# A change to a kernel

A Trainium2 kernel in raw Bass. Each change is traced through the code before it is run; then its result is given, and at the end why.

## The inputs

From the reference program:

~~~python
D_MODEL = 1024
BATCH = 1
SEQ = 512
DEPTH = 1
DEC_BATCH = 8
DEC_SEQ = 16
PAST_LEN = 256
CHUNK = 64
Q_BLOCK = 128
EPS = 1e-6
FOX_HEADS = 8
FOX_HEAD_DIM = 64
FOX_WIDTH = FOX_HEADS * FOX_HEAD_DIM
FORGET_BIAS_INIT = 2.0
MLA_HEADS = 8
MLA_NOPE_DIM = 64
MLA_ROPE_DIM = 32
MLA_V_DIM = 64
MLA_Q_LORA = 256
MLA_KV_LORA = 128
MLA_WIDTH = MLA_HEADS * MLA_V_DIM
ROPE_BASE = 10000.0
MIX_WIDTH = FOX_WIDTH + MLA_WIDTH
OFF_FQ = 0
OFF_FK = OFF_FQ + FOX_WIDTH
OFF_FV = OFF_FK + FOX_WIDTH
OFF_FF = OFF_FV + FOX_WIDTH
OFF_CQ = OFF_FF + FOX_HEADS
OFF_CKV = OFF_CQ + MLA_Q_LORA
OFF_KR = OFF_CKV + MLA_KV_LORA
IN_WIDTH = OFF_KR + MLA_ROPE_DIM
PEER_HEADS = 8
PEER_N_KEYS = 128
PEER_EXPERTS = PEER_N_KEYS * PEER_N_KEYS
PEER_KEY_DIM = 256
PEER_HALF = PEER_KEY_DIM // 2
PEER_TOPK = 16
PEER_TOK_BLOCK = 128
kernel_name = "fox_mla_peer_streaming_step"
F32 = jnp.float32
_drawn_inputs = setup_inputs
def setup_inputs(seed: int = 0) -> dict:
    key = jax.random.key(seed)
    ks = jax.random.split(key, 24)
    n = jax.random.normal
    D = D_MODEL
    return {
        "x_prompt": n(ks[0], (BATCH, SEQ, D), F32),
        "x_sample": n(ks[1], (DEC_BATCH, DEC_SEQ, D), F32),
        "cache_fox_k": n(ks[2], (DEPTH, DEC_BATCH, PAST_LEN, FOX_HEADS, FOX_HEAD_DIM), F32),
        "cache_fox_v": n(ks[3], (DEPTH, DEC_BATCH, PAST_LEN, FOX_HEADS, FOX_HEAD_DIM), F32),
        "cache_fox_logf": jax.nn.log_sigmoid(FORGET_BIAS_INIT + n(ks[4], (DEPTH, DEC_BATCH, PAST_LEN, FOX_HEADS), F32)),
        "cache_mla_ckv": n(ks[5], (DEPTH, DEC_BATCH, PAST_LEN, MLA_KV_LORA), F32),
        "cache_mla_krope": n(ks[6], (DEPTH, DEC_BATCH, PAST_LEN, MLA_ROPE_DIM), F32),
        "g_mix": 1.0 + 0.02 * n(ks[7], (DEPTH, D), F32),
        "w_in": n(ks[8], (DEPTH, D, IN_WIDTH), F32) * D ** -0.5,
        "b_f": FORGET_BIAS_INIT + 0.1 * n(ks[9], (DEPTH, FOX_HEADS), F32),
        "g_q": 1.0 + 0.02 * n(ks[10], (DEPTH, MLA_Q_LORA), F32),
        "w_uq": n(ks[11], (DEPTH, MLA_Q_LORA, MLA_HEADS * (MLA_NOPE_DIM + MLA_ROPE_DIM)), F32) * MLA_Q_LORA ** -0.5,
        "g_kv": 1.0 + 0.02 * n(ks[12], (DEPTH, MLA_KV_LORA), F32),
        "w_ukv": n(ks[13], (DEPTH, MLA_KV_LORA, MLA_HEADS * (MLA_NOPE_DIM + MLA_V_DIM)), F32) * MLA_KV_LORA ** -0.5,
        "w_o": n(ks[14], (DEPTH, MIX_WIDTH, D), F32) * MIX_WIDTH ** -0.5,
        "g_ffn": 1.0 + 0.02 * n(ks[15], (DEPTH, D), F32),
        "w_pq": n(ks[16], (DEPTH, D, PEER_HEADS * PEER_KEY_DIM), F32) * D ** -0.5,
        "peer_sub_keys": n(ks[17], (DEPTH, 2, PEER_HEADS, PEER_N_KEYS, PEER_HALF), F32) * PEER_HALF ** -0.5,
        "peer_u": n(ks[18], (DEPTH, PEER_EXPERTS, D), F32) * D ** -0.5,
        "peer_v": n(ks[19], (DEPTH, PEER_EXPERTS, D), F32) * PEER_HEADS ** -0.5,
        "g_final": 1.0 + 0.02 * n(ks[20], (D,), F32),
    }
def setup_inputs(seed=0):
    import zlib
    import numpy as np
    out = dict(_drawn_inputs(seed))
    spreads = {}
    factors = {'g_mix': 2.823, 'g_q': 6.605, 'g_kv': 3.053, 'g_final': 8.645, 'g_ffn': 5.769}
    for name, (base, spread) in spreads.items():
        noise = np.random.default_rng([zlib.crc32(name.encode()), seed]).standard_normal(out[name].shape)
        drawn = base * np.exp(spread * noise) if base else spread * noise
        out[name] = __import__('jax').numpy.asarray(drawn.astype(out[name].dtype))
    for name, factor in factors.items():
        out[name] = (out[name] * factor).astype(out[name].dtype)
    return out
~~~

## The kernel

This version passes the check below. Parts that the changes do not touch are left out, as marked.

~~~python
from collections import namedtuple
from contextlib import ExitStack
import numpy as np
import concourse.bass as bass
from concourse import mybir
F32 = mybir.dt.float32
F32R = mybir.dt.float32r
BF16 = mybir.dt.bfloat16
U32 = mybir.dt.uint32
ALU = mybir.AluOpType
ACT = mybir.ActivationFunctionType
AX = mybir.AxisListType
P = 128
D = 1024
KD = D // P
SEQ, DB, DS, PAST = 512, 8, 16, 256
TP = SEQ // P
T = TP + 1
NT = T * P
FH, HD = 8, 64
MH, NOPE, ROPE, VD = 8, 64, 32, 64
QL, KVL = 256, 128
L = PAST + DS
R_FF, R_CQ, R_CKV, R_KR = 0, FH, FH + QL, FH + QL + KVL
RW = R_KR + ROPE
FOX_SCALE = float(HD) ** -0.5
MLA_SCALE = float(NOPE + ROPE) ** -0.5
PH, NK, TK = 8, 128, 16
SEL = PH * TK
HALF = TK // 2
CAND = HALF * TK + HALF
EPS = 1e-6
NEG = -1e30
GROUP = 2
TD = 3
NTD = TD * P
TG = T - TD
BLOCKS = NK
PER = 4
STEPS = 2 * PER
GI = SEL // (STEPS * GROUP)
assert TG * GI * STEPS == BLOCKS
CHUNK = 32
CHUNKS = NTD // CHUNK
PART = 8
TURNS = NTD // PART
LAST_ORDER = [*range(TD, T), *range(TD)]
RING = 4
TILES = [(0, 1, 2), (3, 4)]
COUNT = [len(tiles) for tiles in TILES]
PLAN = [(kind, c, i) for kind in ("mla", "fox") for c in range(4) for i in (3, 0, 2, 1)]
FIRST = len(PLAN)
PLAN += [("sample", b, 0) for b in range(DB)]
ALL = len(PLAN)
FOX_START = PLAN.index(("fox", 0, 3))
PAIRS = 8
AT = {
# ... lines 58 to 79 left out
def peer_step_kernel(nc, t_in, t_out):
    def tile(name, shape, dtype=F32, at=None, skip=0):
        return nc.alloc_sbuf_tensor_at(name, shape, dtype, offset=AT[at or name] + skip)
    with ExitStack() as ctx:
        def sem(name):
            return ctx.enter_context(nc.semaphore(name))
# ... lines 86 to 136 left out
        def h_hi(k):
            return h_hi2[k // (KD // 2)][:, k % (KD // 2)]
# ... lines 139 to 165 left out
            def run(block, skip=0):
                at = [skip]
                def cut(name, shape, dtype=F32):
                    t = tile(name + tag, shape, dtype, at=block + tag, skip=at[0])
                    at[0] += -(-4 * int(np.prod(shape[1:])) // 32) * 32
                    return t
                return cut
# ... lines 173 to 187 left out
        GR = [group(0), group(1)]
# ... lines 189 to 219 left out
        spill = nc.dram_tensor("gate_matrix", [P, NK // STEPS, CHUNKS, STEPS * CHUNK], F32, kind="Internal").ap()
        ps = ctx.enter_context(nc.psum_tensor("ps", [P, 8, 512], F32))
# ... lines 222 to 237 left out
        pt_done, pt_copied, pv_done, o_copied = sem("pt_done"), sem("pt_copied"), sem("pv_done"), sem("o_copied")
        lat_copied = sem("lat_copied")
        rows_copied, rows_turned = sem("rows_copied"), sem("rows_turned")
# ... lines 241 to 278 left out
        def keys_of(n):
            kind, _, i = PLAN[n]
            return L if kind == "sample" else (i + 1) * P
        def pair_of(n):
            kind, c, _ = PLAN[n]
            return (kind == "fox") * 4 + c
        def score_bank(n, x):
            return ps[:, (0, 1, 6)[(2 * n + x) % 3] if n < FIRST else 4 + x]
        def turned_bank(n, x):
            return ps[:, 2 + x if n < FIRST else 6 + x]
        def out_cols(n, x):
            return ps[:, 6 + x, 3 * P:4 * P]
        def probabilities(n, x):
            return prob[:, (2 * n + x) % 6] if n < FIRST else probS[:, x]
        def out_banks(t):
            return (0, 2, 0, 0, 2)[t]
        def query_bank(g, h):
            if g == 0:
                return ps[:, 0:2, 0:NTD]
            return ps[:, h % 2, :].rearrange("p (c k) -> p c k", c=2)
        def score_cols(g, h, t, c):
            bank = 2 + t // 2 if g == 0 else 2 + h % 2
            return ps[:, bank, 256 * (t % 2) + c * P:256 * (t % 2) + (c + 1) * P]
        def square_cols(g, h):
            if g == 0:
                return ps[:, 3, 256:256 + COUNT[0]]
            return ps[:, 4 + h % 2, 0:COUNT[1]]
        def flat(x):
            return x[:].rearrange("p s t k -> p (s t) k" if len(x.shape) == 4 else "p s t a b -> p (s t) a b")
        def head_rows(x, pair):
            return [x[:, :, (2 * pair + s) * TK:(2 * pair + s + 1) * TK] for s in range(2)]
# ... lines 310 to 330 left out
        def _(sp):
# ... lines 332 to 341 left out
            ld(selh[0:96], t_in["selh"]).then_inc(c_loaded, 16)
            ld(selb[0:DB * FH], t_in["selb"]).then_inc(c_loaded, 16)
            ld(wk[:], t_in["wk"]).then_inc(wk_loaded, 16)
            for dst, name in ((w_uq, "w_uq"), (w_uk, "w_uk"), (w_uv, "w_uv")):
# ... lines 346 to 365 left out
            def load_rows(g):
                first, n = TILES[g][0] * P, COUNT[g] * P
                ld(GR[g].x2[:], t_in["xr"][first:first + n].rearrange("(t p) c -> p t c", p=P)).then_inc(x2_loaded, 16)
            def load_query_weights(g, h):
                ld(GR[g].wpq[h % 2][:], t_in["wpq"][h]).then_inc(wpq_loaded[h % 2], 16)
            def load_keys(b):
                s = b % 2
                if b >= 2:
                    sp.wait_ge(s_done, 2 * (FIRST + b - 1))
                ld(kTs[:, s, :, 0:PAST], t_in["past_k"][b]).then_inc(keys_in[s], 16)
                ld(ckTs[:, s, 0:PAST], t_in["past_ckvT"][b]).then_inc(keys_in[s], 16)
                ld(krTs[64:96, s, 0:PAST], t_in["past_krT"][b]).then_inc(keys_in[s], 16)
            def load_values(b):
                s = b % 2
                if b >= 2:
                    sp.wait_ge(pv_done, FIRST + b - 1)
                new = slice(SEQ + b * DS, SEQ + (b + 1) * DS)
                ld(vs[:, s], t_in["past_v"][b].rearrange("(j p) c -> p j c", p=P)).then_inc(values_in[s], 16)
                ld(vn[0:DS, s], t_out["fv"][new]).then_inc(values_in[s], 16)
                ld(ckr[:, s], t_in["past_ckv"][b].rearrange("(j p) c -> p j c", p=P)).then_inc(values_in[s], 16)
                ld(ckn[0:DS, s], t_out["ckv"][new]).then_inc(values_in[s], 16)
            def load_out_weights(g, pieces):
                for k in pieces:
                    ld(GR[g].w_o[k][:], t_in["w_o"][:, 2 * k:2 * k + 2]).then_inc(wo_loaded, 16)
# ... lines 390 to 394 left out
            ld(gffn[:], t_in["gffn"]).then_inc(gffn_loaded, 16)
            sp.wait_ge(o_copied, PAIRS)
            ld(iota[:], t_in["iota"]).then_inc(keys_loaded, 16)
            ld(keysT[:], t_in["keysT"]).then_inc(keys_loaded, 16)
# ... lines 399 to 424 left out
            def load_u(block, slot):
                ld(ub[slot][:].rearrange("p k e -> p (k e)"),
                   t_in["peer_uT"][block].rearrange("a p k -> p (a k)")).then_inc(ub_loaded[slot], 16)
            def load_v(block, slot):
                ld(vb[slot][:], t_in["peer_v"][block, :]).then_inc(vb_loaded[slot], 16)
            def load_gates(turn, slot, q):
                cs = slice(q * CHUNKS // 4, (q + 1) * CHUNKS // 4)
                ld(gbuf[:, slot, cs].rearrange("p a c k t -> p (a c k t)"),
                   spill[:, turn, cs, :].rearrange("p a c x -> p (a c x)")).then_inc(gb_loaded, 16)
# ... lines 434 to 466 left out
        def _(pool):
            links = [0]
            def link(ins):
                links[0] += 1
                ins.then_inc(pool_chain, 1)
                pool.wait_ge(pool_chain, links[0])
# ... lines 473 to 487 left out
            nc.gpsimd.tensor_scalar(k_rows[:, :, :, 64:P], ident[mask, mask].unsqueeze(1).unsqueeze(3)
                                    .broadcast_to([TP, MH, TP, 64]), NEG, None, ALU.mult).then_inc(mask_rows, 1)
            pool.wait_ge(mask_rows, 4)
            link(nc.gpsimd.memset(qbd[:], 0.0))
            pool.wait_ge(proj_copied, 23)
            for c in range(4):
                for hh_ in range(2):
                    rows = slice(64 * hh_, 64 * hh_ + 64)
                    nc.gpsimd.tensor_copy(qbd[rows, c, :, hh_, :],
                                          fqS[rows, c, :].rearrange("p (b q) -> p b q", b=DB)).then_inc(qbd_ready, 1)
                    pool.wait_ge(qbd_ready, 2 * c + hh_ + 1)
            decoding = [0, 0]
            def decode(g, oh, index, choices):
                def decode_step(ins):
                    decoding[0] += 1
                    ins.then_inc(decode_chain, 1)
                    pool.wait_ge(decode_chain, decoding[0])
# ... lines 505 to 514 left out
            def second_keys(g, pair):
                decode(g, GR[g].onehot2, GR[g].i16f[:, :, :, 1, :], head_rows(GR[g].e2, pair))
            def first_keys(g, pair):
                decode(g, GR[g].onehot, GR[g].i16f[:, :, :, 0, :], head_rows(GR[g].e1, pair))
            def add_new_keys(b):
                s = b % 2
                new = slice(b * DS, (b + 1) * DS)
                if b >= 2:
                    pool.wait_ge(s_done, 2 * (FIRST + b - 1))
                for i, (dst, src) in enumerate(((kTs[:, s, :, PAST:L], kS[:, :, new]),
                                                (ckTs[:, s, PAST:L], zS[:, 2, new]),
                                                (krTs[64:96, s, PAST:L], zS[64:96, 3, new]))):
                    nc.gpsimd.tensor_copy(dst, src).then_inc(new_keys, 1)
                    pool.wait_ge(new_keys, 3 * b + i + 1)
            def gather(dst, table, slot, e, done):
                nc.gpsimd.indirect_dma_start(
                    out=dst[slot][:, e, :], out_offset=None, in_=t_in[table],
                    in_offset=bass.IndirectOffsetOnAxis(ix[:, slot, e:e + 1], 0),
                    bounds_check=NK * NK - 1, oob_is_err=True).then_inc(done[slot], 16)
            def gather_rows(dst, table, slots, done):
                for s in slots:
                    for e in range(GROUP):
                        gather(dst, table, s, e, done)
            pool.wait_ge(o_copied, PAIRS)
            add_new_keys(0)
            add_new_keys(1)
# ... lines 541 to 578 left out
        def _(act):
            links = [0]
            A = nc.scalar.activation
            def link(ins):
                links[0] += 1
                ins.then_inc(act_chain, 1)
                act.wait_ge(act_chain, links[0])
# ... lines 586 to 650 left out
            for q in range(2):
# ... lines 652 to 654 left out
                A(qps[:, :, 4 * q:4 * q + 4, :].rearrange("p b h q -> p h b q"),
                  ps[:, 4 + q].rearrange("p (h b q) -> p h b q", h=4, b=DB), ACT.Copy).then_inc(qs_ready, 1)
            act.wait_ge(mq_rope, MH)
            A(qrs[64:96].rearrange("p b h q -> p h b q"),
              qmS[64:96].rearrange("p h (b q) -> p h b q", b=DB), ACT.Copy).then_inc(qs_ready, 1)
            def exponentials(n):
                nk = keys_of(n)
                if n >= FIRST:
                    act.wait_ge(pt_done, n)
                elif n >= 3:
                    act.wait_ge(pt_done, n - 2)
                for x in range(2):
                    u = 2 * n + x
                    act.wait_ge(max_ready, u + 1)
                    A(probabilities(n, x)[:, 0:nk], score_bank(n, x)[:, 0:nk], ACT.Exp, bias=stat[:, 0, u % 6:u % 6 + 1],
                      accum_out=stat[:, 1, u % 6:u % 6 + 1]).then_inc(exp_done, 1)
            def copy_transposed(n):
                act.wait_ge(pt_done, n + 1)
                if n >= FIRST:
                    act.wait_ge(pv_done, n)
                    A(probTS[:, :, 0:PAST], ps[:, 6:8, 0:PAST], ACT.Copy)
                    A(probTS[0:DS, :, PAST:PAST + P], ps[0:DS, 6:8, PAST:PAST + P], ACT.Copy).then_inc(pt_copied, 1)
                    return
                if n >= 2:
                    act.wait_ge(pv_done, n - 1)
                nk = keys_of(n)
                A(probT[:, n % 2, :, 0:nk], ps[:, 2:4, 0:nk], ACT.Copy).then_inc(pt_copied, 1)
            def copy_rows(b):
                act.wait_ge(pv_done, FIRST + b + 1)
                if b >= 1:
                    act.wait_ge(rows_turned, b)
                A(rowS[:], out_cols(FIRST + b, 0), ACT.Copy).then_inc(rows_copied, 1)
            def root_norm(t):
                act.wait_ge(ss2_ready, t + 1)
                A(small[:, 45 + t:46 + t], small[:, 40 + t:41 + t], ACT.Sqrt, scale=1.0 / D,
                  bias=eps_col[:, 0:1]).then_inc(rt2_ready, 1)
            def copy_turned(t):
                g, at = (0, t) if t < TD else (1, t - TD)
                for q in range(2):
                    act.wait_ge(h2t_done, 2 * t + q + 1)
                    if g == 0:
                        A(hh[:, 4 * q:4 * q + 4, at * P:(at + 1) * P],
                          ps[:, 4 + q].rearrange("p (c k) -> p c k", c=4), ACT.Copy).then_inc(hh_ready, 1)
                        continue
                    A(GR[g].h2T[:, 4 * q:4 * q + 4, at * P:(at + 1) * P],
                      ps[:, 4 + q].rearrange("p (c k) -> p c k", c=4), ACT.Copy).then_inc(h2t_copied, 1)
            def copy_queries(g, h):
                x = GR[g]
                act.wait_ge(pq_done, PH * g + h + 1)
                act.wait_ge(sc_done, PH * g + h)
                link(A(x.pq[:], query_bank(g, h), ACT.Copy))
                A(x.pq2[:], x.pq[:], ACT.Square).then_inc(pq_copied, 1)
            def copy_scores(g, h):
                x, s = GR[g], h % 2
                act.wait_ge(sc_done, PH * g + h + 1)
                if h >= 2:
                    act.wait_ge(sc_read, PH * g + h - 1)
                cols = x.scb[:, s].rearrange("p t c k -> p (t c k)")
                if g == 0:
                    A(cols[:, 0:512], ps[:, 2], ACT.Copy)
                    A(cols[:, 512:768], ps[:, 3, 0:256], ACT.Copy)
                else:
                    A(cols, ps[:, 2 + s], ACT.Copy)
                A(x.rt[:, s], square_cols(g, h), ACT.Sqrt, scale=1.0 / (2 * P),
                  bias=eps_col[:, 0:1]).then_inc(sc_copied, 1)
            def gap_exponentials(g):
                act.wait_ge(gap_ready, g + 1)
                A(GR[g].gap[:], GR[g].gap[:], ACT.Exp).then_inc(gap_exp, 1)
            def scale_two(k):
                act.wait_ge(asel_ones, k + 1)
                for j in range(PART - 2, PART):
                    tok = k * PART + j
                    ins = A(asel[:, k % RING, j], asel[:, k % RING, j], ACT.Copy, scale=gT[:, tok:tok + 1])
                ins.then_inc(asel_scaled, 1)
            def evict(k):
                c, q = divmod(k, CHUNK // PART)
                if q == 0 and c >= 2:
                    act.wait_ge(g_stored[c % 2], 16 * (c // 2))
                for x in range(2):
                    act.wait_ge(sel_used, 2 * k + x + 1)
                    first = PART * q + 4 * x
                    A(stage[c % 2][:, :, first:first + 4].rearrange("p k t -> p t k"),
                      ps[:, 6 + x].rearrange("p (t k) -> p t k", t=4), ACT.Copy).then_inc(g_copied, 1)
                if q == CHUNK // PART - 1:
                    act.wait_ge(g_copied, 2 * k + 2)
                    nc.scalar.dma_start(spill[:, :, c, :], stage[c % 2][:].rearrange("p (i k) t -> p i (k t)", k=STEPS)).then_inc(g_stored[c % 2], 16)
            for n_ in range(FIRST + 2):
                if n_ < FIRST:
                    exponentials(n_)
                if n_ >= 2:
                    copy_transposed(n_ - 2)
            def round_weights(h, c):
                act.wait_ge(wpq_loaded[h % 2], 16 * (h // 2 + 1))
                if h >= 1:
                    act.wait_ge((wpq_used, pq_done)[c], h)
                feats = slice(c * P, (c + 1) * P)
                A(wpq_hi[:, :, feats], GR[0].wpq[h % 2][:, :, feats], ACT.Copy).then_inc(wpq_rounded, 1)
            for t in TILES[0]:
                if t == 2:
                    round_weights(0, 0)
                    round_weights(0, 1)
                root_norm(t)
                copy_turned(t)
            for h in range(PH):
                if h + 1 < PH:
                    round_weights(h + 1, 0)
                copy_queries(0, h)
                if h + 1 < PH:
                    round_weights(h + 1, 1)
                if h >= 1:
                    copy_transposed(FIRST + h - 1)
                copy_scores(0, h)
                exponentials(FIRST + h)
                if h >= 1:
                    copy_rows(h - 1)
            copy_transposed(ALL - 1)
            copy_rows(DB - 1)
            gap_exponentials(0)
            root_norm(TD)
            root_norm(TD + 1)
            for u, dst in enumerate((gT, i1T, i2T)):
                act.wait_ge(selT_done, u + 1)
                A(dst[:], ps[:, 6 + u % 2, 0:NTD], ACT.Copy).then_inc(selT_copied, 1)
            for stage_, x in later():
                if stage_ == "gates":
                    if x < TURNS:
                        scale_two(x)
                    if x >= 1:
                        evict(x - 1)
                elif stage_ == "normed":
                    copy_turned(x)
                elif stage_ == "queries":
                    copy_queries(1, x)
                elif stage_ == "scores":
                    copy_scores(1, x)
            act.wait_ge(ub_loaded[0], 16)
            A(uh[0][:], ub[0][:], ACT.Copy).then_inc(uh_ready, 1)
            gap_exponentials(1)
            with act.Fori(0, TG) as t:
# ... lines 794 to 821 left out
        def _(pe):
# ... lines 823 to 897 left out
            def scores(n):
                banks = [score_bank(n, x) for x in range(2)]
                if n == 0:
                    pe.wait_ge(mk_copied, 12)
                    pe.wait_ge(kr_copied, MH)
                    pe.wait_ge(mask_rows, 4)
                    pe.wait_ge(qs_ready, 2)
                elif n < FIRST:
                    pe.wait_ge(exp_done, 2 * n - 1)
                elif n == FIRST:
                    pe.wait_ge(h2t_copied, 2 * TD)
                else:
                    pe.wait_ge(exp_done, 2 * n)
                if n == FOX_START:
                    pe.wait_ge(nc_ready, 1)
                kind, c, i = PLAN[n]
                nk = keys_of(n)
                if kind == "mla":
                    for x in range(2):
                        mm(banks[x][:, 0:nk], qm[0:96 + TP, i, 2 * c + x], kmT[0:96 + TP, 2 * c + x, 0:nk],
                           start=True, stop=True).then_inc(s_done, 1)
                    return
                if kind == "fox":
                    for x in range(2):
                        rows = slice(64 * x, 64 * x + 64)
                        mm(banks[x][:, 0:nk], fq[rows, i, c], kT[rows, c, 0:nk], start=True, stop=False)
                    for x in range(2):
                        mm(banks[x][:, 0:nk], selh[0:96, 2 * c + x], nc3[0:96, 0:nk], start=False, stop=False)
                        mm(banks[x][:, i * P:nk], identb, fmask, start=False, stop=True).then_inc(s_done, 1)
                    return
                b, s = c, c % 2
                pe.wait_ge(keys_in[s], 16 * 3 * (b // 2 + 1))
                pe.wait_ge(new_keys, 3 * (b + 1))
                if b == 0:
                    pe.wait_ge(qbd_ready, 8)
                    pe.wait_ge(ncs_ready, 1)
                    pe.wait_ge(qs_ready, 3)
                for c in range(4):
                    mm(banks[0][32 * c:32 * c + 32, 0:L], qbd[:, c, b].rearrange("p h q -> p (h q)"), kTs[:, s, c],
                       start=True, stop=False)
                mm(banks[0][:, 0:L], selb[0:64, b], ncS[0:64], start=False, stop=False)
                mm(banks[0][:, PAST:L], identb, nmask, start=False, stop=True).then_inc(s_done, 1)
                mm(banks[1][:, 0:L], qps[:, b].rearrange("p h q -> p (h q)"), ckTs[:, s], start=True, stop=False)
                mm(banks[1][:, 0:L], qrs[64:96, b].rearrange("p h q -> p (h q)"), krTs[64:96, s],
                   start=False, stop=True).then_inc(s_done, 1)
            def transpose_probabilities(n):
                pe.wait_ge(p_ready, n + 1)
                if n >= 1:
                    pe.wait_ge(pt_copied, n)
                if n > FIRST:
                    pe.wait_ge(o_copied, PAIRS + n - FIRST)
                nk = keys_of(n)
                for x in range(2):
                    for k in range((nk + P - 1) // P):
                        w = min(P, nk - k * P)
                        last = tr(turned_bank(n, x)[0:w, k * P:(k + 1) * P], probabilities(n, x)[:, k * P:k * P + w], ident[:])
                last.then_inc(pt_done, 1)
            def prompt_values(n):
                pe.wait_ge(pt_copied, n + 1)
                pT = probT[:, n % 2]
                kind, c, i = PLAN[n]
                pair = pair_of(n)
                if i == 3 and pair >= 2:
                    pe.wait_ge(o_copied, pair - 1)
                for k in range(i + 1):
                    for x in range(2):
                        v = (vm if kind == "mla" else fv)[:, k, (2 * c + x) * 64:(2 * c + x + 1) * 64]
                        last = mm(ps[64 * x:64 * x + 64, 4 + pair % 2, i * P:(i + 1) * P], v, pT[:, x, k * P:(k + 1) * P],
                                  start=(k == 0), stop=(k == i))
                last.then_inc(pv_done, 1)
            def sample_values(b):
                n, s = FIRST + b, b % 2
                pe.wait_ge(pt_copied, n + 1)
                pe.wait_ge(values_in[s], 16 * 4 * (b // 2 + 1))
                for k in range(3):
                    for c in range(4):
                        rows = slice(0, P if k < 2 else DS)
                        v = vs[:, s, k, c * P:(c + 1) * P] if k < 2 else vn[0:DS, s, c * P:(c + 1) * P]
                        mm(out_cols(n, 0)[32 * c:32 * c + 32], probTS[rows, 0, k * P + 32 * c:k * P + 32 * c + 32], v,
                           start=(k == 0), stop=(k == 2))
                for k in range(3):
                    rows = slice(0, P if k < 2 else DS)
                    v = ckr[:, s, k] if k < 2 else ckn[0:DS, s]
                    last = mm(out_cols(n, 1), v, probTS[rows, 1, k * P:(k + 1) * P], start=(k == 0), stop=(k == 2))
                last.then_inc(pv_done, 1)
            def turn_rows(b):
                pe.wait_ge(rows_copied, b + 1)
                tr(out_cols(FIRST + b, 0), rowS[:], ident[:]).then_inc(rows_turned, 1)
            def project_out(t):
                g, at = (0, t) if t < TD else (1, t - TD)
                first = out_banks(t)
                if at == 0:
                    pe.wait_ge(wo_loaded, 16 * 4 * (g + 1))
                if t == 0:
                    pe.wait_ge(o_copied, PAIRS)
                if t == 2:
                    pe.wait_ge(x2_ready, 1)
                if t == TD:
                    pe.wait_ge(pq_copied, PH)
                if t == T - 1:
                    pe.wait_ge(lat_copied, 1)
                    pe.wait_ge(sc_copied, PH)
                for j in range(2):
                    for c in range(8):
                        last = mm(ps[:, first + j], GR[g].oT[:, c, at * P:(at + 1) * P],
                                  GR[g].w_o[c // 2][:, c % 2, j * 512:(j + 1) * 512], start=(c == 0), stop=(c == 7))
                last.then_inc(out_done, 1)
            def transpose_h2(t):
                pe.wait_ge(h2_ready, t + 1)
                src = h2X[:, t % 2] if t < TD else h2Y[:, t - TD]
                for q in range(2):
                    if t >= 1:
                        pe.wait_ge(h2t_copied, 2 * (t - 1) + q + 1)
                    for c in range(4):
                        k = 4 * q + c
                        last = tr(ps[:, 4 + q, c * P:(c + 1) * P], src[:, k * P:(k + 1) * P], ident[:])
                    last.then_inc(h2t_done, 1)
            def queries(g, h, between=None):
                x, out = GR[g], query_bank(g, h)
                if g == 1:
                    pe.wait_ge(wpq_loaded[h % 2], 16 * (PH // 2 + h // 2 + 1))
                if h == 0:
                    pe.wait_ge(h2t_copied, 2 * (TILES[g][-1] + 1))
                    pe.wait_ge(x2_ready, TILES[g][-1] + 1)
                if g == 0 and h >= 1:
                    pe.wait_ge(pq_copied, h)
                if g == 1 and h >= 2:
                    pe.wait_ge(pq_copied, PH + h - 1)
                for c in range(2):
                    if c == 1 and between is not None:
                        between()
                    for k in range(KD):
                        feats = slice(c * P, (c + 1) * P)
                        if g == 0:
                            if k == 0:
                                pe.wait_ge(wpq_split, 2 * h + c + 1)
                            hi, lo = wpq_hi[:, k, feats], wpq_lo[h % 2][:, k, feats]
                            mm(out[:, c], hi, hh[:, k], start=(k == 0), stop=False)
                            mm(out[:, c], hi, hl[:, k], start=False, stop=False)
                            last = mm(out[:, c], lo, hh[:, k], start=False, stop=(k == KD - 1))
                        else:
                            last = mm(out[:, c], x.wpq[h % 2][:, k, feats], x.h2T[:, k, :],
                                      start=(k == 0), stop=(k == KD - 1))
                    if g == 0 and c == 0:
                        last.then_inc(wpq_used, 1)
                last.then_inc(pq_done, 1)
            def key_scores(g, h):
                x = GR[g]
                pe.wait_ge(pq_copied, PH * g + h + 1)
                if (g, h) == (0, 0):
                    pe.wait_ge(keys_loaded, 32)
                if g == 0 and h >= 1:
                    pe.wait_ge(sc_copied, h)
                if g == 1 and h >= 2:
                    pe.wait_ge(sc_copied, PH + h - 1)
                for t in range(x.count):
                    for c in range(2):
                        mm(score_cols(g, h, t, c), x.pq[:, c, t * P:(t + 1) * P], keysT[:, 2 * h + c],
                           start=True, stop=True)
                for t in range(x.count):
                    for c in range(2):
                        last = mm(square_cols(g, h)[:, t:t + 1], x.pq2[:, c, t * P:(t + 1) * P], ones[:, 0:1],
                                  start=(c == 0), stop=(c == 1))
                last.then_inc(sc_done, 1)
            def turn_choices():
                x = GR[0]
                pe.wait_ge(topk_done, 1)
                pe.wait_ge(decoded, PH)
                pe.wait_ge(o_copied, PAIRS + DB)
                for u, src in enumerate((x.gate, x.e1, x.e2)):
                    if u == 2:
                        pe.wait_ge(selT_copied, 1)
                    for t in range(TD):
                        last = tr(ps[:, 6 + u % 2, t * P:(t + 1) * P], src[:, t], ident[:])
                    last.then_inc(selT_done, 1)
# ... lines 1073 to 1076 left out
                for half in range(2):
                    pe.wait_ge(asel_ready, 2 * k + half + 1)
                    if half == 1:
                        pe.wait_ge(asel_scaled, k + 1)
                    if k >= 1:
                        pe.wait_ge(g_copied, 2 * (k - 1) + half + 1)
                    for j in range(4):
                        tok = 4 * half + j
                        last = mm(ps[:, 6 + half, j * P:(j + 1) * P], bsel[:, k % RING, tok], asel[:, k % RING, tok],
                                  start=True, stop=True)
                    last.then_inc(sel_used, 1)
            for n in range(FIRST + 3):
                if n < FIRST:
                    scores(n)
                if 2 <= n < FIRST + 2:
                    transpose_probabilities(n - 2)
                if n >= 3:
                    prompt_values(n - 3)
            project_out(0)
            for t in TILES[0]:
                if t + 1 < TD:
                    project_out(t + 1)
                transpose_h2(t)
            for h in range(PH):
                queries(0, h, (lambda: turn_rows(h - 2)) if h >= 2 else None)
                scores(FIRST + h)
                if h >= 1:
                    transpose_probabilities(FIRST + h - 1)
                key_scores(0, h)
                if h >= 1:
                    sample_values(h - 1)
            project_out(TD)
            turn_rows(DB - 2)
            transpose_probabilities(ALL - 1)
            sample_values(DB - 1)
            turn_rows(DB - 1)
            pe.wait_ge(o_copied, PAIRS + DB)
            for h in range(MH):
                last = mm(ps[64 * (h % 2):64 * (h % 2) + 64, 4, (h // 2) * P:(h // 2 + 1) * P],
                          w_uv[:, h * VD:(h + 1) * VD], latT[:, h], start=True, stop=True)
            last.then_inc(up_done, 1)
            project_out(TD + 1)
            turn_choices()
            for stage_, x in later():
                if stage_ == "gates":
                    if x >= 1:
                        sum_gates(x - 1)
                elif stage_ == "normed":
                    transpose_h2(x)
                elif stage_ == "queries":
                    queries(1, x)
                elif stage_ == "scores":
                    key_scores(1, x)
            pe.wait_ge(sc_copied, 2 * PH)
            for b in range(2 * TD):
# ... lines 1132 to 1135 left out
            def values_block(s, done, last_block=False):
                for d in range(TD):
                    for n, (a, v) in enumerate(((acth[:, s % 2], vh[:, s % 2]), (acth[:, s % 2], vl[s]),
                                                (actl[:, s % 2], vh[:, s % 2]))):
                        for half in range(2):
                            ins = mm(ps[:, 2 * d + half], a[:, d * P:(d + 1) * P], v[:, half * 512:(half + 1) * 512],
                                     start=False, stop=last_block and n == 2, skip_group_check=True)
                    if last_block or d == TD - 1:
                        ins.then_inc(done, 1)
# ... lines 1145 to 1165 left out
        def _(dve):
            V = nc.vector
            links = [0]
            def link(ins):
                links[0] += 1
                ins.then_inc(dve_chain, 1)
                dve.wait_ge(dve_chain, links[0])
            def low_part(low, full, high, high_ready, count, done):
                dve.wait_ge(high_ready, count)
                V.tensor_tensor(low, full, high.bitcast(F32), ALU.subtract).then_inc(done, 1)
# ... lines 1176 to 1223 left out
            lf = prob[0:FH, 0, :]
            link(V.tensor_scalar(lf.rearrange("p (t k) -> p t k", t=TP), zT[0:FH, :, 3, :], -1.0, None, ALU.mult))
            link(V.memset(prob[0:64, 1, :], 1.0))
            link(V.tensor_tensor_scan(ncT[0:FH], prob[0:FH, 1, :], lf, 0.0, ALU.mult, ALU.add))
# ... lines 1228 to 1235 left out
            for h in range(MH):
# ... lines 1237 to 1246 left out
                dve.wait_ge(mq_rope, h + 1)
            dve.wait_ge(lfs_loaded, 16 * (1 + DB))
            link(V.tensor_scalar(lfs[0:64], lfs[0:64], -1.0, None, ALU.mult))
            V.tensor_tensor_scan(ncS[0:64], prob[0:64, 1, 0:L], lfs[0:64], 0.0, ALU.mult, ALU.add).then_inc(ncs_ready, 1)
            dve.wait_ge(ncs_ready, 1)
            def row_max(n):
                for x in range(2):
                    u = 2 * n + x
                    dve.wait_ge(s_done, u + 1)
                    V.tensor_reduce(stat[:, 0, u % 6:u % 6 + 1], score_bank(n, x)[:, 0:keys_of(n)], AX.X, ALU.max,
                                    negate=True).then_inc(max_ready, 1)
            def normalise(n):
                dve.wait_ge(exp_done, 2 * n + 2)
                x = 2 * n % 6
                link(V.reciprocal(stat[:, 1, x:x + 2], stat[:, 1, x:x + 2]))
                for x in (x, x + 1):
                    pr = probabilities(n, x % 2)[:, 0:keys_of(n)]
                    ins = V.tensor_scalar(pr, pr, stat[:, 1, x:x + 1], None, ALU.mult)
                ins.then_inc(p_ready, 1)
            def copy_out(n):
                kind, c, i = PLAN[n]
                if kind != "sample":
                    if i == 1:
                        row, bank = 4 * (kind == "mla") + c, ps[:, 4 + pair_of(n) % 2]
                        dve.wait_ge(pv_done, n + 1)
                        V.tensor_copy(GR[0].oT[:, row, :], bank[:, 0:NTD])
                        V.tensor_copy(GR[1].oT[:, row, 0:P], bank[:, NTD:SEQ]).then_inc(o_copied, 1)
                    return
                dve.wait_ge(rows_turned, c + 1)
                new = slice(P + c * DS, P + (c + 1) * DS)
                for x in range(2):
                    rows = slice(64 * x, 64 * x + 64)
                    V.tensor_copy(GR[1].oT[rows, 0:4, new],
                                  out_cols(n, 0)[rows].rearrange("p (c x) -> p c x", c=4)[:, :, DS * x:DS * x + DS])
                V.tensor_copy(latT[:, :, c * DS:(c + 1) * DS],
                              out_cols(n, 1).rearrange("p (h q) -> p h q", h=MH)).then_inc(o_copied, 1)
            def norm(t):
                g, at = (0, t) if t < TD else (1, t - TD)
                x2 = GR[g].x2[:, at]
                h2 = h2X[:, t % 2] if g == 0 else h2Y[:, at]
                if at == 0:
                    dve.wait_ge(x2_loaded, 16 * (g + 1))
                    dve.wait_ge(gffn_loaded, 16)
                dve.wait_ge(out_done, t + 1)
                V.tensor_tensor(x2, x2, ps[:, out_banks(t):out_banks(t) + 2].rearrange("p a b -> p (a b)"),
                                ALU.add).then_inc(x2_ready, 1)
                dve.wait_ge(x2_ready, t + 1)
                if t == 2:
                    dve.wait_ge(h2t_done, 2)
                V.tensor_tensor_reduce(out=h2, in0=x2, in1=x2, scale=1.0, scalar=0.0, op0=ALU.mult,
                                       op1=ALU.add, accum_out=small[:, 40 + t:41 + t]).then_inc(ss2_ready, 1)
                dve.wait_ge(rt2_ready, t + 1)
                link(V.reciprocal(small[:, 45 + t:46 + t], small[:, 45 + t:46 + t]))
                V.scalar_tensor_tensor(out=h2, in0=x2, scalar=small[:, 45 + t:46 + t], in1=gffn[:],
                                       op0=ALU.mult, op1=ALU.mult).then_inc(h2_ready, 1)
            def top16(src, rest, val, idx, read=None):
                final = len(src) - 1
                for k, (a, v) in enumerate(zip(src, val)):
# ... lines 1305 to 1308 left out
                for k, (a, r_, v, i_) in enumerate(zip(src, rest, val, idx)):
                    V.max_index(i_[:, 0:8], v[:, 0:8], a)
                    ins = V.match_replace(r_, v[:, 0:8], a, NEG)
                    if k == final:
                        link(ins)
                        if read is not None:
                            dve.sem_inc(read, 1)
                    yield
# ... lines 1317 to 1326 left out
            def half_choices(g, h):
                x, s = GR[g], h % 2
                dve.wait_ge(sc_copied, PH * g + h + 1)
                V.reciprocal(x.rs[:, s], x.rt[:, s])
                halves = [(t, c) for t in range(x.count) for c in range(2)]
                yield from top16([x.scb[:, s, t, c] for t, c in halves], [x.sr[:, t, c] for t, c in halves],
                                 [x.v16[:, s, t, c] for t, c in halves], [x.i16[:, s, t, c] for t, c in halves], sc_read)
            def pair_choices(g, pair):
                x = GR[g]
                n = 2 * x.count
                square = [P, n, TK, TK]
                spots = [(s, t) for s in range(2) for t in range(x.count)]
                gaps = head_rows(x.gap, pair)
                for s in range(2):
                    vs_ = x.v16[:, s].rearrange("p t c k -> p t (c k)")
                    ins = V.tensor_tensor(vs_, vs_, x.rs[:, s].unsqueeze(2).broadcast_to([P, x.count, 2 * TK]), ALU.mult)
                link(ins)
                yield
                if pair >= 1:
                    dve.wait_ge(decoded, PH * g + 2 * pair - 1)
                cand = x.cand[:].rearrange("p s t k -> p (s t) k")
                v_rows, v_cols = (x.v16[:, :, :, c, :].rearrange("p s t k -> p (s t) k") for c in range(2))
                V.tensor_tensor(cand[:, :, 0:HALF * TK].rearrange("p n (a b) -> p n a b", a=HALF),
                                v_rows[:, :, 0:HALF].unsqueeze(3).broadcast_to([P, n, HALF, TK]),
                                v_cols.unsqueeze(2).broadcast_to([P, n, HALF, TK]), ALU.add)
                link(V.tensor_tensor(cand[:, :, HALF * TK:], v_rows[:, :, HALF:],
                                     v_cols[:, :, 0:1].broadcast_to([P, n, HALF]), ALU.add))
                yield
                yield from top16([x.cand[:, s, t] for s, t in spots], [x.candr[:, s, t] for s, t in spots],
                                 [x.cv[:, s, t] for s, t in spots], [x.ci[:, s, t] for s, t in spots])
                V.tensor_scalar(x.hi[:], x.ci[:], 4, None, ALU.logical_shift_right)
                link(V.tensor_scalar(x.lo[:], x.ci[:], TK - 1, None, ALU.bitwise_and))
                link(V.scalar_tensor_tensor(out=x.outer[:], in0=x.ci[:], scalar=float(HALF * TK), in1=x.lo[:],
                                            op0=ALU.is_ge, op1=ALU.mult))
                yield
                V.tensor_tensor(x.hi[:], x.hi[:], x.outer[:], ALU.add)
                V.tensor_tensor(x.lo[:], x.lo[:], x.outer[:], ALU.subtract)
                for s in range(2):
                    ins = V.tensor_tensor(gaps[s], x.cv[:, s], x.cv[:, s, :, 0:1].broadcast_to([P, x.count, TK]), ALU.subtract)
                link(ins)
                yield
                if pair >= 1:
                    dve.wait_ge(decoded, PH * g + 2 * pair)
                V.tensor_copy(x.i16f[:], x.i16[:])
                for pos, oh in ((x.lo, x.onehot2), (x.hi, x.onehot)):
                    V.tensor_tensor(flat(oh), flat(pos).unsqueeze(3).broadcast_to(square),
                                    iota[:, 0:TK].unsqueeze(1).unsqueeze(1).broadcast_to(square),
                                    ALU.is_equal).then_inc(onehot_ready, 1)
                    yield
            def gate_values(g):
                x = GR[g]
                dve.wait_ge(gap_exp, g + 1)
                per_head = x.gap[:].rearrange("p t (h k) -> p (t h) k", h=PH)
                link(V.tensor_reduce(x.gsum[:, 0], per_head, AX.X, ALU.add))
                link(V.reciprocal(x.gsum[:, 1], x.gsum[:, 0]))
                V.tensor_tensor(x.gate[:].rearrange("p t (h k) -> p (t h) k", h=PH), per_head,
                                x.gsum[:, 1].unsqueeze(2).broadcast_to([P, x.count * PH, TK]), ALU.mult).then_inc(topk_done, 1)
# ... lines 1384 to 1403 left out
            for n_ in range(FIRST + 4):
                if n_ < FIRST:
                    row_max(n_)
                if 1 <= n_ <= FIRST:
                    normalise(n_ - 1)
                if n_ >= 4:
                    copy_out(n_ - 4)
            def low_turned(t):
                for q in range(2):
                    at = (slice(None), slice(4 * q, 4 * q + 4), slice(t * P, (t + 1) * P))
                    low_part(hl[at], ps[:, 4 + q].rearrange("p (c k) -> p c k", c=4), hh[at],
                             hh_ready, 2 * t + q + 1, h2t_copied)
            def low_weights(h, c):
                at = (slice(None), slice(None), slice(c * P, (c + 1) * P))
                low_part(wpq_lo[h % 2][at], GR[0].wpq[h % 2][at], wpq_hi[at], wpq_rounded, 2 * h + c + 1, wpq_split)
            norm(0)
            norm(1)
            low_turned(0)
            norm(2)
            low_turned(1)
            low_weights(0, 0)
            low_turned(2)
            low_weights(0, 1)
            dve.wait_ge(keys_loaded, 32)
            def finish(items):
                for _ in items:
                    pass
            def some(items, count):
                for _ in range(count):
                    next(items, None)
            row_max(FIRST)
            low_weights(1, 0)
            normalise(FIRST)
            low_weights(1, 1)
            for h in range(1, PH + 1):
                items = half_choices(0, h - 1)
                some(items, 14)
                if h >= 2:
                    copy_out(FIRST + h - 2)
                if h + 1 < PH:
                    low_weights(h + 1, 0)
                some(items, 6)
                if h < PH:
                    row_max(FIRST + h)
                some(items, 4)
                if h < PH:
                    normalise(FIRST + h)
                if h + 1 < PH:
                    low_weights(h + 1, 1)
                finish(items)
                if h == PH:
                    copy_out(ALL - 1)
                    dve.wait_ge(up_done, 1)
                    V.tensor_copy(GR[1].oT[:, 4:8, P:2 * P], ps[:, 4].rearrange("p (c k) -> p c k", c=4)).then_inc(lat_copied, 1)
                if h % 2 == 0:
                    finish(pair_choices(0, h // 2 - 1))
            dve.sem_inc(gap_ready, 1)
            gate_values(0)
            norm(TD)
            norm(TD + 1)
            y = GR[1]
            def indices(columns):
                return V.scalar_tensor_tensor(out=eidx[:].rearrange("p (t k) -> p t k", t=TG)[:, :, columns],
                                              in0=y.e1[:, :, columns], scalar=float(NK), in1=y.e2[:, :, columns],
                                              op0=ALU.mult, op1=ALU.add)
            for stage_, x in later():
                if stage_ == "gates":
                    if x < TURNS:
                        make_gates(x)
                elif stage_ == "half":
                    finish(half_choices(1, x))
                    if x == PH - 1:
                        low_part(ul[0][:], ub[0][:], uh[0][:], uh_ready, 1, ul_ready)
                elif stage_ == "pair":
                    finish(pair_choices(1, x))
                    if x == 1:
                        indices(slice(0, 2 * TK)).then_inc(eidx_ready, 1)
            dve.sem_inc(gap_ready, 1)
            dve.wait_ge(onehot_ready, 2 * PH)
            link(V.tensor_tensor(flat(y.onehot), flat(y.onehot), y.i16f[:, :, :, 0, :].rearrange("p s t k -> p (s t) k").unsqueeze(2)
# ... lines 1484 to 1497 left out
            with dve.Fori(0, TG) as t:
                row = lambda x: x[:, bass.ds(t, 1), :].rearrange("p a k -> p (a k)")
                with dve.Fori(0, GI) as j:
                    i = t * GI + j
# ... lines 1502 to 1533 left out
            def scale_rows(t, rows):
                link(V.reciprocal(small[:, 50 + t:51 + t], small[:, 45 + t:46 + t]))
                V.scalar_tensor_tensor(out=yout[:, t], in0=rows, scalar=small[:, 50 + t:51 + t], in1=gfin[:],
                                       op0=ALU.mult, op1=ALU.mult).then_inc(y_ready, 1)
# ... lines 1538 to 1547 left out
def _rope_tables():
    half = ROPE // 2
    inv = (np.float32(10000.0) ** (-np.arange(half, dtype=np.float32) / np.float32(half))).astype(np.float32)
    pos = np.concatenate([np.arange(SEQ), np.tile(PAST + np.arange(DS), DB)]).astype(np.float32)
    ang = pos[:, None] * inv[None, :]
    return np.cos(ang).astype(np.float32), np.sin(ang).astype(np.float32)
def _constants():
    cos, sin = _rope_tables()
    j = np.arange(P) % 32
    sign = np.where(j < 16, -1.0, 1.0).astype(np.float32)[:, None]
    c_rope = np.stack([cos.T[j % 16], sin.T[j % 16] * sign], 1) * np.float32(MLA_SCALE)
    c_rrow = np.stack([cos, sin]).reshape(2, T, P, 16).transpose(2, 0, 1, 3)
    selh = np.zeros((3, 32, FH, P), mybir.dt.np(BF16))
    selh[:, np.arange(FH), np.arange(FH)] = 1
    selb = np.zeros((DB, FH, DB, FH, DS), np.float32)
    for b in range(DB):
        for h in range(FH):
            selb[b, h, b, h] = 1
    q, k = np.arange(P)[:, None], np.arange(P)[None]
    fmask = np.where(k <= q, 0, NEG)
    mmask = np.where(k // 64 <= q // 64, 0, NEG)
    nmask = np.where(np.arange(DS)[None] <= q % DS, 0, NEG)
    cb = np.concatenate([np.eye(P), fmask, mmask, nmask], 1).astype(mybir.dt.np(BF16))
    return {"ident": np.eye(P, dtype=np.float32), "ones": np.ones((P, P), np.float32), "c_rope": c_rope.astype(np.float32),
            "c_rrow": c_rrow, "iota": np.broadcast_to(np.arange(NK, dtype=np.float32), (P, NK)), "selh": selh.reshape(96, FH, P), "selb": selb.reshape(DB * FH, DB, P), "cb": cb}
def _arrays(i):
    f = lambda x: np.asarray(x)
    fold = lambda w: w.reshape(KD, P, -1).transpose(1, 0, 2)
    x = np.concatenate([f(i["x_prompt"]).reshape(SEQ, D), f(i["x_sample"]).reshape(DB * DS, D)])
    w_in = f(i["w_in"])[0]
    fw = FH * HD
    w_ukv = f(i["w_ukv"])[0].reshape(KVL, MH, NOPE + VD)
    w_uq = f(i["w_uq"])[0].reshape(2, P, MH, NOPE + ROPE).transpose(1, 0, 2, 3)
    r1, r2 = w_uq[..., NOPE:NOPE + 16], w_uq[..., NOPE + 16:]
    ck = f(i["cache_fox_k"])[0].reshape(DB, PAST, 4, P)
    keys = f(i["peer_sub_keys"])[0]
    tile = lambda v: np.broadcast_to(v, (P,) + v.shape)
# ... lines 1585 to 1605 left out
_OUTS = {"y": (NT, D), "fk": (NT, FH * HD), "fv": (NT, FH * HD), "logf": (NT, FH), "ckv": (NT, KVL), "krope": (NT, ROPE)}
def kernel(**inputs):
# ... lines 1608 to 1611 left out
    for name, a in _arrays(inputs).items():
        a = np.ascontiguousarray(a)
        arrays[f"in_{name}"] = a
        t_in[name] = nc.dram_tensor(f"in_{name}", a.shape, mybir.dt.from_np(a.dtype), kind="ExternalInput").ap()
    for name, shape in _OUTS.items():
        t_out[name] = nc.dram_tensor(f"out_{name}", shape, F32, kind="ExternalOutput").ap()
# ... lines 1618 to 1626 left out
~~~

## The check

Each version is built for the chip and then run in the instruction-level simulator with its race detector on. The run must end, and the outputs must be finite and agree with the reference within bounds. A version can fail by a data race, a semaphore race, a deadlock, NaN or inf, wrong values, a read of memory that it has not written, or a refusal by the build. The simulator fills memory that was never written with NaN and refuses most reads of bytes that still belong to an earlier tile. The race detector takes semaphore waits and drains, with what follows from them, as order. Queue order serves between TensorE's matmuls and transposes, except in the row-tile case below; on another engine it does not order a compute instruction's write after an earlier compute instruction's read, whatever the distance. It also counts as data races, when nothing orders them, two engines on one PSUM bank and 32-partition quadrant, reads included; two matmuls from different row tiles of one tiling mode into one bank and quadrant; and two Pool instructions in which different Q7 cores both read or both write the same 16 partitions, the cores being counted from each operand's start partition. A wait on an engine's compute instruction covers its earlier compute instructions. Most reads of SBUF or PSUM bytes last written under another tensor's name are refused, padding included.

## Change 1, to the kernel above

~~~diff
--- before.py
+++ after.py
@@ -944,8 +944,6 @@
                 pe.wait_ge(p_ready, n + 1)
                 if n >= 1:
                     pe.wait_ge(pt_copied, n)
-                if n > FIRST:
-                    pe.wait_ge(o_copied, PAIRS + n - FIRST)
                 nk = keys_of(n)
                 for x in range(2):
                     for k in range((nk + P - 1) // P):
@@ -969,6 +967,8 @@
                 n, s = FIRST + b, b % 2
                 pe.wait_ge(pt_copied, n + 1)
                 pe.wait_ge(values_in[s], 16 * 4 * (b // 2 + 1))
+                if b >= 1:
+                    pe.wait_ge(o_copied, PAIRS + b)
                 for k in range(3):
                     for c in range(4):
                         rows = slice(0, P if k < 2 else DS)
@@ -1437,26 +1437,34 @@
             low_weights(1, 1)
             for h in range(1, PH + 1):
                 items = half_choices(0, h - 1)
-                some(items, 14)
+                behind_pair = h % 2 == 1 and h > 1
+                some(items, 4)
+                if h % 2 == 0:
+                    normalise(FIRST + h - 1)
+                if behind_pair and h + 1 < PH:
+                    low_weights(h + 1, 0)
+                some(items, 8)
                 if h >= 2:
                     copy_out(FIRST + h - 2)
+                if not behind_pair and h + 1 < PH:
+                    low_weights(h + 1, 0)
+                some(items, 4)
                 if h + 1 < PH:
-                    low_weights(h + 1, 0)
-                some(items, 6)
+                    low_weights(h + 1, 1)
+                some(items, 4)
                 if h < PH:
                     row_max(FIRST + h)
-                some(items, 4)
-                if h < PH:
-                    normalise(FIRST + h)
-                if h + 1 < PH:
-                    low_weights(h + 1, 1)
                 finish(items)
                 if h == PH:
                     copy_out(ALL - 1)
                     dve.wait_ge(up_done, 1)
                     V.tensor_copy(GR[1].oT[:, 4:8, P:2 * P], ps[:, 4].rearrange("p (c k) -> p c k", c=4)).then_inc(lat_copied, 1)
                 if h % 2 == 0:
-                    finish(pair_choices(0, h // 2 - 1))
+                    items = pair_choices(0, h // 2 - 1)
+                    some(items, 8)
+                    if h < PH:
+                        normalise(FIRST + h)
+                    finish(items)
             dve.sem_inc(gap_ready, 1)
             gate_values(0)
             norm(TD)
~~~

### Trace

1. The hunks.
- Hunk 1, PE `transpose_probabilities`: drops `pe.wait_ge(o_copied, PAIRS + n - FIRST)`. Touches `turned_bank` (banks 6, 7) and `o_copied`.
- Hunk 2, PE `sample_values(b)`: adds `pe.wait_ge(o_copied, PAIRS + b)` for b >= 1, before the matmuls into `out_cols`.
- Hunk 3, DVE loop over h = 1..8: reorders `normalise`, `low_weights`, `copy_out`, `row_max` among the steps of `half_choices` and `pair_choices`. Touches `p_ready`, `max_ready`, `wpq_split`, `o_copied`, `stat`, `probS`, `wpq_lo`. No new buffer, shape or operand.

2. Constants. FIRST = 2·4·4 = 32, ALL = 40, PAIRS = 8. The prompt `copy_out` increments `o_copied` once per pair (i == 1), 8 in all. Sample `copy_out(32+c)` brings it to 9+c. The removed wait at n = 33 was 8+1 = 9, that is `copy_out(32)`; at n it was `copy_out(n-1)`. The new wait at b is 8+b, which is `copy_out(32+b-1)`: the same count, now one PE call later.

3. Banks 6 and 7 in the sample phase.
- `turned_bank(n, x)` is `ps[:, 6 + x]`; with L = 272 the transposes write columns 0:128, 128:256 on 128 partitions, and 256:384 on partitions 0:16.
- `out_cols(n, x)` is `ps[:, 6 + x, 3 * P:4 * P]`, columns 384:512 of the same banks.
- ACT `copy_transposed` reads `ps[:, 6:8, 0:PAST]`; ACT `copy_rows` reads `out_cols(FIRST + b, 0)`, bank 6.
- DVE `copy_out` reads `out_cols(n, 0)[rows]` (partitions 0:64 and 64:128) and `out_cols(n, 1)` (all 128), after `dve.wait_ge(rows_turned, c + 1)`.
The columns are disjoint but bank and quadrants are shared. The Trainium skill, "PSUM — Partial Sum Buffer", states that two engines on one bank and quadrant collide even at different addresses, so the guard must go by bank. The check counts this as a data race.

4. New DVE order, run by hand (T = `transpose_probabilities`).
- h=1: `low_weights(2,0)`, `(2,1)`, `row_max(33)`.
- h=2: `normalise(33)`, `copy_out(32)`, `low_weights(3,0)`, `(3,1)`, `row_max(34)`, then in the pair part `normalise(34)`.
- h=3: `low_weights(4,0)`, `copy_out(33)`, `low_weights(4,1)`, `row_max(35)`.
- h=4: `normalise(35)`, `copy_out(34)`, ..., `row_max(36)`, `normalise(36)`.
- h=8: `normalise(39)`, `copy_out(38)`, `copy_out(39)`.
Each `normalise(33..39)` occurs once and in order, so `p_ready` counts are intact. The old order had `copy_out(n-2)` before `normalise(n)`, and the removed wait covered `copy_out(n-1)`.

5. Is T(33) ordered against `copy_out(32)`? PE order at h=2: `queries(0,2)` with `turn_rows(0)` at c == 1, `scores(34)`, T(33), `key_scores(0,2)`, `sample_values(1)`.
- `turn_rows(0)` increments `rows_turned` to 1, which releases `copy_out(32)` on DVE to read banks 6 and 7.
- Waits on PE from there to T(33): `wpq_split` >= 2·2+1+1 = 6, met by `low_weights(2,1)` in DVE trip 1, before `copy_out(32)`.
- `exp_done` >= 68 in `scores(34)`: `exponentials(33)`, which rests on `max_ready` 68 from `row_max(33)`, trip 1.
- `keys_in`, `new_keys`: `load_keys(2)` and `add_new_keys(2)` wait on `s_done` >= 66, a PE count. Their call sites are left out.
- `p_ready` >= 34: `normalise(33)`, which stands before `copy_out(32)` in trip 2.
- `pt_copied` >= 33: `copy_transposed(32)`, on ACT in trip 1, behind `pt_done` 33 and `pv_done` 32.
None of these printed waits follows from `copy_out(32)`. In the other direction, `copy_out(32)` waits only on `rows_turned` 1; the DVE waits before it are `sc_copied` >= 2 (`key_scores(0,1)`, PE trip 1) and `exp_done` 68, neither after T(33). A hidden wait on `o_copied` 9 at the call sites cannot be excluded from print, but no printed line gives it. The PE writes of T(33) and the DVE reads of `copy_out(32)` share banks 6 and 7, all four quadrants, with no order in either direction: a bank conflict by the detector's rule, whatever the timing.

6. The ACT side of the same gap. `copy_transposed(33)` waits on `pt_done` 34 and `pv_done` 33. Earlier ACT waits in trip 2: `round_weights(3,1)` on `pq_done` 3, `copy_queries(0,2)` on `pq_done` 3 and `sc_done` 2. Previously `pt_done` 34 carried the `o_copied` 9 wait. Now its read of `ps[:, 6:8, 0:PAST]` is unordered against the DVE reads of `copy_out(32)`, and reads against reads count as well. This is a second conflict, one step behind the first.

7. Middle and last trips. T(34) at PE h=3 waits on `p_ready` 35, `normalise(34)`, which is after `copy_out(32)` but before `copy_out(33)` in trip 3. `wpq_split` 8 is `low_weights(3,1)`, trip 2. So T(34) meets `copy_out(33)` unordered. T(39) follows `turn_rows(6)` and waits on `normalise(39)`, which precedes `copy_out(38)`. The pattern repeats for every n from 33 to 39.

8. What the moved wait does close. `sample_values(1)` overwrites columns 384:512 after `o_copied` >= 9, so the bytes that `copy_out(32)` reads are not overwritten early. The byte-level hazard is closed by `pe.wait_ge(o_copied, PAIRS + b)`; the bank-level one is not.

9. Can the new order deadlock before the conflict?
- DVE trip 1: `low_weights(2,0)` needs `wpq_rounded` 5, `round_weights(2,0)` at the head of ACT trip 1, behind `wpq_used` 2 from `queries(0,1)`, which needs `wpq_split` 3, issued before the loop. It is met.
- `low_weights(2,1)` needs `wpq_rounded` 6, behind `pq_done` 2, which needs `wpq_split` 4. Met. `row_max(33)` needs `s_done` 68 from `scores(33)`, behind `exp_done` 66.
- DVE trip 2: `normalise(33)` needs `exponentials(33)`, behind `pt_done` 33 and `max_ready` 68, both earlier. `copy_out(32)` needs `turn_rows(0)`, behind `copy_rows(0)` and `wpq_split` 5.
- Trip 3: `copy_out(33)` needs `turn_rows(1)`, behind `wpq_split` 7 (trip 2) and `copy_rows(1)`, which follows `exponentials(34)` (`row_max(34)`, trip 2) and `sample_values(1)` (`o_copied` 9, trip 2). No cycle forms.

10. Other buffers. `exponentials(n)` writes `probS` after `pt_done` n, which follows `normalise(n-1)` through `p_ready`. `stat` slots: n=33 uses 66%6 = 0,1; n=34 uses 2,3; n=35 uses 4,5, so the delayed `normalise` meets no reuse. `low_weights(3,1)` writes `wpq_lo[1]` after `wpq_rounded` 8, behind `pq_done` 3, which covers the reads of `queries(0,1)`. The `some` counts only shift placement and `finish(items)` exhausts each generator; the yields of `top16` are partly left out.

11. Weighing. The printed waits show no deadlock, no new operand and no byte overwritten early. The first fault expected is the PE transpose of n = 33 into banks 6 and 7 against the DVE reads of `copy_out(32)`, unordered on every schedule by the printed lines, followed by the ACT read in `copy_transposed(33)`. The forecast is a data race by PSUM bank conflict.

Verdict before the run: it fails with a data race (chance of passing: 5 in 100).

### Result

The version failed with a data race.

~~~text
PsumBankConflict: PSUM bank conflict (core 0): PE WRITE(ps) and the earlier DVE READ(ps) both use PSUM bank 6, partitions 0-31, and nothing orders them: the earlier instruction is DVE instruction #387 and engine PE is only synchronized with DVE instructions through #372.
Prior Instruction I-6660 : DVE TensorCopy wait:S[rows_turned]>=1 out=[dt.float32@oTY_154_set+128:[[2048, 64], [256, 4], [1, 16]]] in=[dt.float32@ps_set+3456:[[4096, 64], [32, 4], [1, 16]]] 
Current Instruction I-4047 :  PE Matmult wait:S[pt_copied]>=33 out=[dt.float32@ps_set+3072:[[4096, 128], [1, 128]]] in=[dt.float32@ident_49_set:[[128, 128], [1, 128]], dt.float32@probS_107_set:[[544, 128], [1, 128]]] start_tensor_calc=True stop_tensor_calc=True is_transpose=True tile_size=(128, 128) tile_position=(0, 0) 
~~~

## Trying a fix

Step 5 found it: PE's transpose (`pt_copied` >= 33, `probS` into bank 6) meets DVE #387, `copy_out(32)` behind `rows_turned` >= 1, while PE is synchronized only through #372. The `o_copied` wait must precede `transpose_probabilities`' writes, which also covers step 6; `sample_values` is too late.

~~~diff
--- before.py
+++ after.py
@@ -945,4 +945,6 @@
                 if n >= 1:
                     pe.wait_ge(pt_copied, n)
+                if n > FIRST:
+                    pe.wait_ge(o_copied, PAIRS + n - FIRST)
                 nk = keys_of(n)
                 for x in range(2):
~~~

For n = 33 to 39 the wait orders `copy_out(n-1)` before the transpose, and through `pt_done` before ACT's `copy_transposed(n)`. Its producer needs only `turn_rows(n-33)`, earlier on PE, so the printed order closes no cycle, even with the reordered `normalise`. The wait in `sample_values` becomes redundant but harmless. The remaining risk is a fault in the DVE reorder that this conflict hid, notably `normalise` behind the `decoded` wait, whose Pool order is left out. Chance of passing: 88 in 100.

The patched version passed the check.

The run confirms the restored wait. It cures the fault and gives up overlap of these transposes with `copy_out(n-1)`; the patched version was not run on a chip. Hunk 1 is taken back; the DVE reorder stays, its hunk not run alone. "Its producer needs only `turn_rows(n-33)`" is false: DVE's queue holds waits before `copy_out`, such as `sc_copied` and `exp_done`. The now redundant wait in `sample_values` could go.

## Why change 1 failed

Before the change, `pe.wait_ge(o_copied, PAIRS + n - FIRST)` held each transpose with n > FIRST behind the DVE reads of `copy_out(n-1)`. The rule, in the message and in the Trainium skill, "PSUM — Partial Sum Buffer", goes by bank and quadrant, so disjoint columns do not help. On a chip the page reports, for accesses that overlap in time, a collision error and mostly wrong data for the reader.

The trace in hindsight. Step 5 decided it, on the bank rule of step 3. One remark of step 2 is false: the moved wait is not one PE call later, since `key_scores(0, h)` stands between `transpose_probabilities(FIRST + h - 1)` and `sample_values(h - 1)`; only for b = 7 are the two calls adjacent. Step 5 left open whether left-out call sites carry an order after `copy_out(32)`; the message settles that none reaches PE before this transpose. Step 10 rested partly on the left-out yields of `top16`. The conflicts of step 6 and of the later trips in step 7 were not reached in the failing run. The patched version does not have them: each later transpose has its own `o_copied` count, and `copy_transposed(n)` follows it through `pt_done`.

To carry over. When a semaphore wait is moved later on an engine's queue, list every PSUM access that it no longer precedes, on that engine and on engines that wait on it, and compare those that nothing else orders with the other engines' accesses by bank and quadrant, not by columns. A wait that still protects the bytes may have stopped protecting the bank.
